# A change to a kernel

A Trainium2 kernel in Tile. Each change is traced through the code before it is run; then its result is given, and at the end why.

## The inputs

From the reference program:

~~~python
D_MODEL = 2048
BATCH = 1
SEQ = 512
DEPTH = 1
DEC_BATCH = 8
DEC_SEQ = 8
PAST_LEN = 4096
PAGE_SIZE = 128
LRU_WIDTH = D_MODEL // 2
SC_WIDTH = D_MODEL - LRU_WIDTH
LRU_HEADS = 16
LRU_HEAD_DIM = LRU_WIDTH // LRU_HEADS
LRU_CONV = 4
LRU_C = 8.0
SC_GROUPS = 16
SC_CONV = 3
IN_COLS = 2 * LRU_WIDTH + 3 * SC_WIDTH
PEER_HEADS = 8
N_KEYS = 128
N_EXPERTS = N_KEYS * N_KEYS
PEER_TOPK = 16
QUERY_DIM = 256
HALF_DIM = QUERY_DIM // 2
PEER_BLOCK = 128
EPS = 1e-6
kernel_name = "hymba_rglru_shortconv_peer_adaln_step"
_drawn_inputs = setup_inputs
def setup_inputs(seed: int = 0) -> dict:
    key = jax.random.key(seed)
    ks = jax.random.split(key, 32)
    f32 = jnp.float32
    nrm = lambda k, shape, s: jax.random.normal(k, shape, f32) * s
    d = D_MODEL
    a0 = jax.random.uniform(ks[20], (DEPTH, LRU_WIDTH), f32, 0.9, 0.999)
    sig = a0 ** (1.0 / LRU_C)
    return {
        "x_prompt": nrm(ks[0], (BATCH, SEQ, d), 1.0),
        "x_sample": nrm(ks[1], (DEC_BATCH, DEC_SEQ, d), 1.0),
        "c_prompt": nrm(ks[2], (BATCH, d), 1.0),
        "c_sample": nrm(ks[3], (DEC_BATCH, d), 1.0),
        "state_lru_h": nrm(ks[4], (DEPTH, DEC_BATCH, LRU_WIDTH), 0.5),
        "state_lru_conv": nrm(ks[5], (DEPTH, DEC_BATCH, LRU_CONV - 1, LRU_WIDTH), 1.0),
        "state_sconv": nrm(ks[6], (DEPTH, DEC_BATCH, SC_CONV - 1, SC_WIDTH), 1.0),
        "w_ada": nrm(ks[7], (DEPTH, d, 6 * d), 0.3 * d ** -0.5),
        "b_ada": nrm(ks[8], (DEPTH, 6 * d), 0.01),
        "norm1_g": 1.0 + nrm(ks[9], (DEPTH, d), 0.02),
        "norm2_g": 1.0 + nrm(ks[10], (DEPTH, d), 0.02),
        "w_in": nrm(ks[11], (DEPTH, d, IN_COLS), d ** -0.5),
        "lru_conv_w": nrm(ks[12], (DEPTH, LRU_CONV, LRU_WIDTH), LRU_CONV ** -0.5),
        "lru_conv_b": nrm(ks[13], (DEPTH, LRU_WIDTH), 0.01),
        "lru_wa": nrm(ks[14], (DEPTH, LRU_HEADS, LRU_HEAD_DIM, LRU_HEAD_DIM), LRU_HEAD_DIM ** -0.5),
        "lru_ba": nrm(ks[15], (DEPTH, LRU_WIDTH), 0.01),
        "lru_wx": nrm(ks[16], (DEPTH, LRU_HEADS, LRU_HEAD_DIM, LRU_HEAD_DIM), LRU_HEAD_DIM ** -0.5),
        "lru_bx": nrm(ks[17], (DEPTH, LRU_WIDTH), 0.01),
        "lru_lambda": jnp.log(sig / (1.0 - sig)),
        "sconv_w": nrm(ks[18], (DEPTH, SC_CONV, SC_WIDTH), SC_CONV ** -0.5),
        "gnorm_lru_g": 1.0 + nrm(ks[19], (DEPTH, LRU_WIDTH), 0.02),
        "gnorm_sc_g": 1.0 + nrm(ks[21], (DEPTH, SC_WIDTH), 0.02),
        "w_out": nrm(ks[22], (DEPTH, d, d), d ** -0.5),
        "peer_wq": nrm(ks[23], (DEPTH, d, PEER_HEADS * QUERY_DIM), d ** -0.5),
        "peer_sub_keys": nrm(ks[24], (DEPTH, 2, N_KEYS, HALF_DIM), HALF_DIM ** -0.5),
        "peer_u": nrm(ks[25], (DEPTH, N_EXPERTS, d), d ** -0.5),
        "peer_v": nrm(ks[26], (DEPTH, N_EXPERTS, d), 0.3),
        "final_g": 1.0 + nrm(ks[27], (d,), 0.02),
    }
def setup_inputs(seed=0):
    import zlib
    import numpy as np
    out = dict(_drawn_inputs(seed))
    spreads = {}
    factors = {'norm2_g': 42.897,
     'lru_ba': 30.896,
     'lru_bx': 8.0,
     'gnorm_lru_g': 92.943,
     'gnorm_sc_g': 87.816,
     'final_g': 22.396}
    for name, (base, spread) in spreads.items():
        noise = np.random.default_rng([zlib.crc32(name.encode()), seed]).standard_normal(out[name].shape)
        drawn = base * np.exp(spread * noise) if base else spread * noise
        out[name] = __import__('jax').numpy.asarray(drawn.astype(out[name].dtype))
    for name, factor in factors.items():
        out[name] = (out[name] * factor).astype(out[name].dtype)
    return out
~~~

## The kernel

This version passes the check below. Parts that the changes do not touch are left out, as marked.

~~~python
from contextlib import ExitStack
import concourse.bass as bass
from concourse import mybir
F32 = mybir.dt.float32
F32R = mybir.dt.float32r
I32 = mybir.dt.int32
U32 = mybir.dt.uint32
AF = mybir.ActivationFunctionType
ALU = mybir.AluOpType
AX = mybir.AxisListType
PSUM = bass.MemoryType.PSUM
DRAM = bass.MemoryType.DRAM
D = 2048
KD = 16
NP = 512
NB = 8
NS = 8
T = NP + NB * NS
HT = T // 2
NCTX = 1 + NB
W = 1024
KW = 8
EPS = 1e-6
NEG = -3.0e38
NA = 448
NG = T - NA
GS = 4
LEAD = 1
TC = 64
NCH = NA // TC
CH = 1024
RB = 4
EARLY = 16
SHARE = 4
OPS = 2
NE = 128
TK = 16
HD = 8
C_BADA = 0
C_N1 = 96
C_N2 = 112
# ... lines 42 to 47 left out
C_GN = 216
C_FG = 232
C_ALL = 248
def r32(ap):
    return ap.bitcast(F32)
def build(ctx, tc, A, O, dbg=None):
    nc = tc.nc
    V, S, PE, G = nc.vector, nc.scalar, nc.tensor, nc.gpsimd
    const = ctx.enter_context(tc.tile_pool(name="const", bufs=1))
    hp = ctx.enter_context(tc.tile_pool(name="hp", bufs=1))
    ws = ctx.enter_context(tc.tile_pool(name="ws", bufs=1))
    dr = ctx.enter_context(tc.tile_pool(name="dr", bufs=1, space=DRAM))
    def dump(name, ap):
        if dbg is not None and name in dbg:
            nc.sync.dma_start(dbg[name], ap)
    cols = const.tile([128, C_ALL], F32, name="cols")
    nc.sync.dma_start(cols, A["cols"])
    ones = const.tile([128, 128], F32, name="ones")
# ... lines 66 to 69 left out
    G.iota(iota, pattern=[[1, 128]], base=0, channel_multiplier=0, allow_small_or_imprecise_dtypes=True)
    rowi = const.tile([128, 1], F32, name="rowi")
    G.iota(rowi, pattern=[[0, 1]], base=0, channel_multiplier=1, allow_small_or_imprecise_dtypes=True)
    ident = const.tile([128, 128], F32, name="ident")
    V.tensor_scalar(ident, iota, rowi, None, op0=ALU.is_equal)
    def col(c, n):
        return cols[:, c:c + n]
# ... lines 77 to 80 left out
    def stream_w(src, nm, share=8):
        his, los = [], []
        for hf in range(2):
            raw = ws.tile([128, 8, 128], F32, name=f"raw_{nm}_{hf}", tag="wraw", bufs=2)
            nc.sync.dma_start(raw, src[:, 8 * hf:8 * hf + 8, :])
            hi = ws.tile([128, 8, 128], F32R, name=f"whi_{nm}_{hf}", tag="whi", bufs=2)
            S.activation(hi, raw, AF.Copy)
            lo = ws.tile([128, 8, 128], F32R, name=f"wlo_{nm}_{hf}", tag="wlo", bufs=2)
            lo_engine(share).tensor_sub(lo, raw, r32(hi))
            his.append(hi)
            los.append(lo)
        return his, los
    def mm3(outs, his, los, movs):
        for k in range(KD):
            wh, wl = his[k // 8][:, k % 8, :], los[k // 8][:, k % 8, :]
            for st, pick in ((wh, 0), (wh, 1), (wl, 0)):
                first = k == 0 and st is wh and pick == 0
# ... lines 98 to 107 stand in the diff
        V.tensor_mul(t, t, out)
        V.tensor_scalar(t, t, -0.5, 1.5, op0=ALU.mult, op1=ALU.add)
        V.tensor_mul(out, out, t)
    ATILES = [(i, min(128, NA - i)) for i in range(0, NA, 128)]
    BTILES = [(i, min(128, NG - i)) for i in range(0, NG, 128)]
    hhi = hp.tile([128, KD * T], F32R, name="hhi")
    hlo = hp.tile([128, KD * T], F32R, name="hlo")
    x1d = dr.tile([128, KD, T], F32, name="x1d")
    mods = {}
    p1 = ExitStack()
    c1 = p1.enter_context(tc.tile_pool(name="c1", bufs=1))
    big = p1.enter_context(tc.tile_pool(name="big", bufs=1))
    adap = p1.enter_context(tc.tile_pool(name="adap", bufs=3))
    wk = p1.enter_context(tc.tile_pool(name="wk", bufs=1))
    pp = p1.enter_context(tc.tile_pool(name="pp", bufs=2, space=PSUM))
    pa = p1.enter_context(tc.tile_pool(name="pa", bufs=1, space=PSUM))
    pst = p1.enter_context(tc.tile_pool(name="pst", bufs=2, space=PSUM))
    ct = c1.tile([128, KD, NCTX], F32, name="ct")
    nc.sync.dma_start(ct, A["ct"])
    sel = c1.tile([128, NCTX], F32, name="sel")
# ... lines 128 to 182 stand in the diff
        return m[:, k, 1:NCTX, None].to_broadcast([128, NB, NS])
    def s4(ap):
# ... lines 185 to 230 stand in the diff
    nc.sync.dma_start(cst, A["st_c"])
    sst = c1.tile([128, KW, NB, 2], F32, name="sst")
    nc.sync.dma_start(sst, A["st_s"])
    gw = []
    for n in ("lru_wa", "lru_wx"):
# ... lines 236 to 238 left out
    hb = c1.tile([128, 16], F32, name="hb")
    V.tensor_scalar(hb, col(C_BA, 16), 0.5, None, op0=ALU.mult)
# ... lines 241 to 246 left out
    S.activation(t0, t0, AF.Exp, scale=-1.0)
    V.tensor_scalar(t1, t0, 2.0, None, op0=ALU.add)
# ... lines 249 to 255 left out
    V.tensor_mul(t2, t2, t0)
    V.tensor_scalar(sp, lam, -1.0, 0.0, op0=ALU.mult, op1=ALU.max)
    V.scalar_tensor_tensor(sp, t2, 2.0, sp, op0=ALU.mult, op1=ALU.add)
    m2sp = c1.tile([128, KW], F32, name="m2sp")
    V.tensor_scalar(m2sp, sp, -2.0, None, op0=ALU.mult)
# ... lines 261 to 268 stand in the diff
    LX = 3 + NP + NB * (3 + NS)
    LN = LX - 3
    SO = 3 + NP
    LC = 2 + NP + NB * (2 + NS)
    LM = LC - 2
    CO = 2 + NP
    NX = NP - HT
    def smp(ap, off, w, a, b):
        return ap[:, off:off + NB * (w + NS)].rearrange("p (b s) -> p b s", s=w + NS)[:, :, a:b]
    st_h = c1.tile([128, KW, NCTX], F32, name="o_st_h")
# ... lines 279 to 288 stand in the diff
        S.activation(xp[:, 3 + HT:3 + NP], p[:, 1, :NX], AF.Copy)
# ... lines 290 to 301 stand in the diff
                pg = pst.tile([128, 512], F32, name=f"pg{i}_{hc}_{q}", tag="st")
# ... lines 303 to 309 stand in the diff
        V.tensor_scalar(e[:, n], tr[:, n], -1.0, 1.0, op0=ALU.mult, op1=ALU.add)
        V.reciprocal(e[:, n], e[:, n])
        V.scalar_tensor_tensor(e[:, n], tr[:, n], 2.0, e[:, n], op0=ALU.mult, op1=ALU.mult)
        V.tensor_scalar(a[:, n], e[:, n], 1.0, None, op0=ALU.add)
        V.scalar_tensor_tensor(e[:, n], e[:, n], 2.0, e[:, n], op0=ALU.add, op1=ALU.mult)
        S.activation(e[:, n], e[:, n], AF.Sqrt, scale=-1.0)
        V.scalar_tensor_tensor(u[:, n], ti[:, n], 1.0, xc[:, n], op0=ALU.add, op1=ALU.mult)
# ... lines 317 to 323 stand in the diff
        hs[i] = h
    def gate(i, p):
        yg = wk.tile([128, T], F32, name=f"yg{i}", tag="yg", bufs=2)
        S.activation(yg.rearrange("p (a b) -> p a b", a=2), p[:, :, :HT], AF.Gelu_apprx_tanh)
        V.tensor_mul(o[:, i, :NP], hs[i][:, :NP], yg[:, :NP])
        V.tensor_mul(s3(o[:, i, NP:]), smp(hs[i], SO, 3, 0, 8), s3(yg[:, NP:]))
# ... lines 330 to 334 left out
    def sc_x(i, p):
        c = sc_t[i]
        cx = wk.tile([128, LC], F32, name=f"cx{i}", tag="xp", bufs=2)
# ... lines 338 to 344 left out
        cv = wk.tile([128, LC], F32, name=f"cv{i}", tag="xc", bufs=2)
        w = lambda k: cols[:, C_SW + k * KW + i:C_SW + k * KW + i + 1]
        V.tensor_scalar(cv[:, :LM], cx[:, :LM], w(0), None, op0=ALU.mult)
        for k in range(1, 3):
            V.scalar_tensor_tensor(cv[:, :LM], cx[:, k:k + LM], w(k), cv[:, :LM], op0=ALU.mult, op1=ALU.add)
        sc_t[i] = cv
    def sc_b(i, p):
        cv = sc_t[i]
        j = KW + i
# ... lines 354 to 392 stand in the diff
        xk = wk.tile([128, T], F32, name=f"xk{k}", tag="yg", bufs=2)
        nc.sync.dma_start(xk, A["xt"][:, k, :])
        V.scalar_tensor_tensor(x1[:, k, :HT], p[:, 0, :HT], g1[:, k, 0:1], xk[:, :HT], op0=ALU.mult, op1=ALU.add)
        V.scalar_tensor_tensor(x1[:, k, HT:NP], p[:, 1, :NX], g1[:, k, 0:1], xk[:, HT:NP], op0=ALU.mult, op1=ALU.add)
# ... lines 397 to 412 stand in the diff
    p1.close()
    if dbg is not None and dbg.get("stop") == 1:
        return
    ps2 = ctx.enter_context(tc.tile_pool(name="ps2", bufs=1, space=PSUM))
    def pbank(tag, nm, bufs):
        return ps2.tile([128, 512], F32, name=nm, tag=tag, bufs=bufs)
    actp = ctx.enter_context(tc.tile_pool(name="actp", bufs=3))
    p2 = ExitStack()
    rt = p2.enter_context(tc.tile_pool(name="rt", bufs=1))
    p2q = ExitStack()
    keys = rt.tile([128, 2, 128], F32, name="keys")
    nc.sync.dma_start(keys, A["keys"])
    i16 = rt.tile([128, TK], F32, name="i16")
# ... lines 426 to 433 stand in the diff
        topv[kind, i] = rt.tile([128, HD, TK], F32, name=f"topv{kind}{i}")
        isel[kind, i] = rt.tile([128, 2, HD * TK], F32, name=f"isel{kind}{i}")
    rq = p2q.enter_context(tc.tile_pool(name="rq", bufs=1))
    def top16(vals, idx, src):
        V.max(vals[:, 0:8], src)
# ... lines 439 to 444 left out
    def route_head(h, qt, kind, i, o_, n):
        r = rows(kind, n)
        nm = f"{kind}{i}_{h}"
        base = o_ + (NA if kind == "B" else 0)
        pc = pbank("g", f"sc{nm}", 2)
        for p in range(2):
            lhs = qt[p][:, base:base + n]
            if r != n:
                lhs = lhs[:, None, :].to_broadcast([128, r // n, n])
# ... lines 454 to 476 left out
    def softmax(kind, i, n):
# ... lines 478 to 483 left out
        V.tensor_reduce(sm[:r], t[:r], axis=AX.X, op=ALU.add)
        V.reciprocal(sm[:r], sm[:r])
        V.tensor_tensor(t[:r], t[:r], sm[:r, :, None].to_broadcast([r, HD, TK]), op=ALU.mult)
    for h in range(HD):
        qt = []
# ... lines 489 to 498 stand in the diff
    gidx, gwt, nslot = [], [], []
    NH = D // CH
    for i, (o_, n) in enumerate(BTILES):
        softmax("B", i, n)
        ns = HD * TK * n // 128
# ... lines 504 to 519 left out
    for i, (o_, n) in enumerate(ATILES):
# ... lines 521 to 523 left out
        for j, src in enumerate(srcs):
# ... lines 525 to 527 left out
    for c in range(NCH):
        stg = rg.tile([128, 128, TC], F32, name=f"stg{c}", tag="stg", bufs=2)
        for b in range(TC // 4):
            pg = pbank("g", f"G{c}_{b}", 2)
# ... lines 532 to 540 left out
        nc.sync.dma_start(gd[c], stg)
    def u_tile(i):
        his, los = stream_w(A["ut"][i], f"u{i}")
        pu = pbank("u", f"pu{i}", 2)
        mm3([pu[:, :NA]], his, los, [movA])
# ... lines 546 to 553 stand in the diff
    accB = [accp.tile([128, D], F32, name=f"accB{i}") for i in range(len(BTILES))]
    ep = ctx.enter_context(tc.tile_pool(name="ep", bufs=1))
    identr = ep.tile([128, 128], F32R, name="identr")
    V.tensor_copy(identr, ident)
    ctx.enter_context(tc.manual_schedule())
    fetches, uses = [], []
    def gather_tile(i):
        o_, n = BTILES[i]
        ns = nslot[i]
        st, rows_ = {}, {}
        def start():
            h2t = ep.tile([128, D], F32, name=f"h2t{i}", tag="h2t", bufs=1)
            for k in range(KD):
# ... lines 567 to 573 stand in the diff
                if k % 4 == 3:
                    S.activation(h2t[:, (k - 3) * 128:(k + 1) * 128], pt, AF.Copy)
            V.memset(accB[i], 0.0)
            st["h2t"] = h2t
            st["dots"] = ep.tile([128, NH, ns], F32, name=f"dots{i}", tag="dots", bufs=1)
            st["w"] = ep.tile([128, ns], F32, name=f"gw{i}", tag="gw", bufs=1)
        def fetch(tab, j, hf):
            row = ep.tile([128, CH], F32, name=f"g{tab}{i}_{j}_{hf}", tag="row", bufs=RB)
# ... lines 582 to 584 left out
        def dot(j, hf):
            row = rows_.pop(("u", j, hf))
# ... lines 587 to 594 left out
        def add(j, hf):
            row = rows_.pop(("v", j, hf))
# ... lines 597 to 617 left out
    def gather_to(frac):
        n = min(len(uses), int(frac * len(uses)))
        while gu[0] < n:
            while gf[0] < min(len(fetches), gu[0] + RB):
                fetches[gf[0]]()
# ... lines 623 to 635 stand in the diff
    parts, gsb, ahl, acts, later = {}, {}, {}, {}, []
# ... lines 637 to 658 stand in the diff
        parts[n] = (hi, lo)
    def load_g(g):
        if g < NGR and g not in gsb:
            t = ep.tile([128, NCH, GS * TC], F32, name=f"gsb{g}", tag="gsb", bufs=2)
            nc.sync.dma_start(t, gd[:, :, g * GS:(g + 1) * GS, :].rearrange("c p i t -> p c (i t)"))
            gsb[g] = t
    def weigh_act(i, act):
        g, j = divmod(i, GS)
        V.tensor_tensor(act.rearrange("p (c t) -> p c t", t=TC), act.rearrange("p (c t) -> p c t", t=TC),
                        gsb[g][:, :, j * TC:(j + 1) * TC], op=ALU.mult)
        def rest():
            hi = ep.tile([128, NA], F32R, name=f"ahi{i}", tag="ahi", bufs=GS + LEAD)
            lo = ep.tile([128, NA], F32R, name=f"alo{i}", tag="alo", bufs=GS + LEAD)
            split(hi, lo, act)
            ahl[i] = (hi, lo)
        later.append(rest)
    def run_later():
        while later:
            later.pop(0)()
    g2 = mods[5]
# ... lines 679 to 685 stand in the diff
        for kk in range(8):
            k = 8 * c + kk
            for a, (st, mv) in enumerate(((hi, 0), (hi, 1), (lo, 0))):
                PE.matmul(pu[:, :NA], st[:, kk, :], movA[mv](k), start=k == 0 and a == 0, stop=k == KD - 1 and a == 2)
        run_later()
        if c == 1:
            act = actp.tile([128, NA], F32, name=f"act{i}", tag="act")
# ... lines 693 to 709 stand in the diff
            if g == 0:
                V.tensor_copy(ak, pv[:, :NA])
            elif g < NGR - 1:
                V.tensor_add(ak, ak, pv[:, :NA])
            if g == NGR - 2:
                xk = ep.tile([128, NA], F32, name=f"xf{k}", tag="xf", bufs=2)
                nc.sync.dma_start(xk, x1d[:, k, :NA])
                V.scalar_tensor_tensor(ak, ak, g2[:, k, 0:1], xk, op0=ALU.mult, op1=ALU.add)
            if g == NGR - 1:
                V.scalar_tensor_tensor(ak, pv[:, :NA], g2[:, k, 0:1], ak, op0=ALU.mult, op1=ALU.add)
                sq = ep.tile([128, NA], F32, name=f"sqf{k}", tag="row", bufs=RB)
                S.activation(sq, ak, AF.Square)
                S.activation(ak, ak, AF.Copy, scale=cols[:, C_FG + k:C_FG + k + 1])
                if k == 0:
                    fin["psa"] = pbank("u", "psa", 2)
                later.append(lambda sq=sq, k=k: PE.matmul(fin["psa"][:, :NA], ones, sq, start=k == 0, stop=k == KD - 1))
    def finish_b():
        x2b = ep.tile([128, KD, NG], F32, name="x2b", tag="h2t", bufs=1)
        nc.sync.dma_start(x2b, x1d[:, :, NA:])
        selB = {}
        for i, (o_, n) in enumerate(BTILES):
            selB[i] = ident
            if n != 128:
                sb = ep.tile([128, n], F32, name=f"selB{i}", tag="row", bufs=RB)
                V.tensor_copy(sb, ident[:, :n])
                for q in range(1, 128 // n):
# ... lines 736 to 776 stand in the diff
            v_piece(n, it_[1], it_[2])
# ... lines 778 to 786 stand in the diff
def layout(inp):
    import numpy as np
    c = np.ascontiguousarray
    def pk(v):
        return v.reshape(-1, 128).T
    def wt(w):
        return c(w.reshape(KD, 128, -1, 128).transpose(2, 1, 0, 3))
    x = np.concatenate([inp["x_prompt"].reshape(NP, D), inp["x_sample"].reshape(NB * NS, D)], 0)
    cc = np.concatenate([inp["c_prompt"], inp["c_sample"]], 0)
    cols = np.concatenate([pk(inp[n].reshape(-1)) for n in (
# ... lines 797 to 799 left out
    return {
# ... lines 801 to 808 left out
        "lru_wx": c(inp["lru_wx"][0].reshape(KW, 2, 64, 64).transpose(1, 2, 0, 3).reshape(128, KW, 64)),
        "st_h": c(inp["state_lru_h"][0].reshape(NB, KW, 128).transpose(2, 1, 0)),
        "st_c": c(inp["state_lru_conv"][0].reshape(NB, 3, KW, 128).transpose(3, 2, 0, 1)),
        "st_s": c(inp["state_sconv"][0].reshape(NB, 2, KW, 128).transpose(3, 2, 0, 1)),
        "keys": c(inp["peer_sub_keys"][0].transpose(2, 0, 1)),
# ... lines 814 to 820 stand in the diff
    import numpy as np
    c = np.ascontiguousarray
    y = r["y"].transpose(2, 1, 0).reshape(T, D)
    h = r["o_st_h"].transpose(2, 1, 0).reshape(NCTX, W)
    cv = r["o_st_c"].transpose(2, 3, 1, 0).reshape(NCTX, 3, W)
# ... lines 826 to 829 left out
def kernel(**inputs):
# ... lines 831 to 836 left out
    A = {n: nc.dram_tensor(n, a.shape, mybir.dt.from_np(a.dtype), kind="ExternalInput").ap()
         for n, a in arrays.items()}
    O = {n.replace("o_", ""): nc.dram_tensor(n, s, F32, kind="ExternalOutput").ap() for n, s in OUTS.items()}
# ... lines 840 to 843 left out
~~~

## The check

Each version is built for the chip and then run in the instruction-level simulator with its race detector on. The run must end, and the outputs must be finite and agree with the reference within bounds. A version can fail by a data race, a semaphore race, a deadlock, NaN or inf, wrong values, a read of memory that it has not written, or a refusal by the build. The simulator fills memory that was never written with NaN and refuses most reads of bytes that still belong to an earlier tile. Tile gives a tile its slot at its first write; tiles of one tag take their slots in the order in which the code first writes them, while other ready work may be reordered; a deadlock over slots is found when the kernel is built.

## Change 1, to the kernel above

~~~diff
--- before.py
+++ after.py
@@ -98,10 +98,8 @@
                 last = k == KD - 1 and st is wl
                 for o, mv in zip(outs, movs):
                     PE.matmul(o, st, mv[pick](k), start=first, stop=last)
-    def rstd(ps_views, n, out, tmp):
-        for ps, a, b in ps_views:
-            V.tensor_scalar(tmp[0][:, a:b], ps, 1.0 / n, EPS, op0=ALU.mult, op1=ALU.add)
-        m, t = tmp
+    def rstd(out, ps, n, m, t):
+        V.tensor_scalar(m, ps, 1.0 / n, EPS, op0=ALU.mult, op1=ALU.add)
         S.activation(t, m, AF.Sqrt)
         V.reciprocal(out, t)
         V.tensor_mul(t, m, out)
@@ -128,55 +126,66 @@
     V.tensor_add(sel, ident[:, 0:NCTX], ident[:, 32:32 + NCTX])
     V.tensor_add(sel, sel, ident[:, 64:64 + NCTX])
     V.tensor_add(sel, sel, ident[:, 96:96 + NCTX])
-    th = c1.tile([128, KD, NCTX], F32, name="th")
+    cpad = c1.tile([128, KD, 32], F32, name="cpad")
+    V.memset(cpad, 0.0)
+    th = cpad[:, :, 0:NCTX]
     S.activation(th, ct, AF.Tanh, scale=0.5)
     V.tensor_scalar(th, th, 0.5, 0.5, op0=ALU.mult, op1=ALU.add)
-    cpad = c1.tile([128, KD, 32], F32, name="cpad")
-    V.memset(cpad, 0.0)
-    V.tensor_mul(cpad[:, :, 0:NCTX], th, ct)
-    def ada_section(j):
-        pm = pa.tile([128, KD, NCTX], F32, name=f"pm{j}", tag="pm")
-        for hc in range(4):
-            acc = pa.tile([128, 512], F32, name=f"ada{j}_{hc}", tag="ada")
-            for kq in range(4):
-                w = adap.tile([128, 4, 512], F32, name=f"wa{j}_{hc}_{kq}", tag="wa")
-                nc.sync.dma_start(
-                    w, A["w_ada"][kq * 512:(kq + 1) * 512,
-                                  j * D + hc * 512:j * D + (hc + 1) * 512].rearrange("(g p) c -> p g c", p=128))
-                for g in range(4):
-                    PE.matmul(acc[32 * g:32 * g + 32, :], cpad[:, 4 * kq + g, :], w[:, g, :],
-                              start=kq == 0, stop=kq == 3)
-            part = wk.tile([128, 512], F32, name=f"part{j}_{hc}", tag="part", bufs=1)
-            S.activation(part, acc, AF.Copy)
-            for s in range(4):
-                PE.matmul(pm[:, hc * 4 + s, :], part[:, s * 128:(s + 1) * 128], sel, start=True, stop=True)
-        m = (const if j == 5 else c1).tile([128, KD, NCTX], F32, name=f"mod{j}")
-        V.tensor_tensor(m, pm, col(C_BADA + j * KD, KD)[:, :, None].to_broadcast([128, KD, NCTX]), op=ALU.add)
-        mods[j] = m
-    def scale_vec(j, c):
-        V.scalar_tensor_tensor(mods[j], mods[j], 1.0, col(c, KD)[:, :, None].to_broadcast([128, KD, NCTX]),
-                               op0=ALU.add, op1=ALU.mult)
-    def sq_stats(src, k, n, ps, nm):
+    V.tensor_mul(th, th, ct)
+    pms = {}
+    def ada_mm(j, hc):
+        acc = pa.tile([128, 512], F32, name=f"ada{j}_{hc}", tag="ada")
+        for kq in range(4):
+            w = adap.tile([128, 4, 512], F32, name=f"wa{j}_{hc}_{kq}", tag="wa")
+            nc.sync.dma_start(
+                w, A["w_ada"][kq * 512:(kq + 1) * 512,
+                              j * D + hc * 512:j * D + (hc + 1) * 512].rearrange("(g p) c -> p g c", p=128))
+            for g in range(4):
+                PE.matmul(acc[32 * g:32 * g + 32, :], cpad[:, 4 * kq + g, :], w[:, g, :],
+                          start=kq == 0, stop=kq == 3)
+        part = wk.tile([128, 512], F32, name=f"part{j}_{hc}", tag="part", bufs=1)
+        S.activation(part, acc, AF.Copy)
+        pms[j, hc] = part
+    def ada_out(j, hc):
+        part = pms.pop((j, hc))
+        pm = pa.tile([128, 4, NCTX], F32, name=f"pm{j}_{hc}", tag="pm")
+        for s in range(4):
+            PE.matmul(pm[:, s, :], part[:, s * 128:(s + 1) * 128], sel, start=True, stop=True)
+        if hc == 0:
+            mods[j] = (const if j == 5 else c1).tile([128, KD, NCTX], F32, name=f"mod{j}")
+        m = mods[j][:, 4 * hc:4 * hc + 4, :]
+        def b(c):
+            return col(c + 4 * hc, 4)[:, :, None].to_broadcast([128, 4, NCTX])
+        V.tensor_tensor(m, pm, b(C_BADA + j * KD), op=ALU.add)
+        if j in (1, 4):
+            V.scalar_tensor_tensor(m, m, 1.0, b(C_N1 if j == 1 else C_N2), op0=ALU.add, op1=ALU.mult)
+    def square_sum(src, k, st, nm):
         if k == 0:
-            ps.append(wk.tile([128, T], F32, name=f"sqa_{nm}", tag="R", bufs=1))
-            S.activation(ps[2], src, AF.Square)
+            st.append(wk.tile([128, T], F32, name=f"sqa_{nm}", tag="R", bufs=1))
+            S.activation(st[0], src, AF.Square)
         else:
             sq = wk.tile([128, T], F32, name=f"sq_{nm}_{k}", tag="sq", bufs=2)
             S.activation(sq, src, AF.Square)
-            (G if k % 2 and k < n - 1 else V).tensor_add(ps[2], ps[2], sq)
-        if k == n - 1:
-            for i in range(2):
-                PE.matmul(ps[i][:, :HT], ones, ps[2][:, i * HT:(i + 1) * HT], start=True, stop=True)
-    def stat_psum(nm):
-        return [pst.tile([128, 512], F32, name=f"st_{nm}_{i}", tag="st") for i in range(2)]
-    def finish_stats(ps, n, nm):
+            (G if k % 2 and k < 7 else V).tensor_add(st[0], st[0], sq)
+    TB = [0, 128, 256, 384, T - 128]
+    def norm_stats(st, n, nm):
+        pc = pa.tile([128, len(TB)], F32, name=f"pc_{nm}", tag="pm")
+        for i, a in enumerate(TB):
+            PE.matmul(pc[:, i:i + 1], st[0][:, a:a + 128], ones[:, 0:1], start=True, stop=True)
+        c = wk.tile([128, 3, len(TB)], F32, name=f"rc_{nm}", tag="rc", bufs=1)
+        rstd(c[:, 0, :], pc, n, c[:, 1, :], c[:, 2, :])
         out = wk.tile([128, T], F32, name=f"R_{nm}", tag="R", bufs=1)
-        tmp = [wk.tile([128, T], F32, name=f"Rt_{nm}_{i}", tag="sq", bufs=2) for i in range(2)]
-        rstd([(ps[i][:, :HT], i * HT, (i + 1) * HT) for i in range(2)], n, out, tmp)
+        pr = [pst.tile([128, 512], F32, name=f"st_{nm}_{i}", tag="st") for i in range(2)]
+        for i in range(4):
+            PE.matmul(pr[0][:, i * 128:(i + 1) * 128], c[:, 0, i:i + 1].to_broadcast([128, 128]), ident,
+                      start=True, stop=True)
+        PE.matmul(pr[1][:, :64], c[:, 0, 4:5].to_broadcast([128, 128]), ident[:, 64:], start=True, stop=True)
+        S.activation(out[:, :NP], pr[0], AF.Copy)
+        S.activation(out[:, NP:], pr[1][:, :64], AF.Copy)
         return out
-    def split(hi, lo, src):
+    def split(hi, lo, src, eng=V):
         S.activation(hi, src, AF.Copy)
-        V.tensor_sub(lo, src, r32(hi))
+        eng.tensor_sub(lo, src, r32(hi))
     def ctx_b(m, k):
         if isinstance(k, slice):
             return m[:, k, 1:NCTX, None].to_broadcast([128, k.stop - k.start, NB, NS])
@@ -185,46 +194,49 @@
         return ap.rearrange("p k (b s) -> p k b s", s=NS)
     def s3(ap):
         return ap.rearrange("p (b s) -> p b s", s=NS)
-    def modulate(src, R, jscale, jshift, dst, nm):
+    hv = (hhi.rearrange("p (k t) -> p k t", t=T), hlo.rearrange("p (k t) -> p k t", t=T))
+    def modulate(src, R, jscale, jshift, k0, nk, nm):
         sc, sh = mods[jscale], mods[jshift]
-        for k in range(KD):
+        for k in range(k0, k0 + nk):
             m = wk.tile([128, NP], F32, name=f"m_{nm}_{k}", tag="sq", bufs=2)
+            hi, lo = hv[0][:, k, :NP], hv[1][:, k, :NP]
             if R is None:
                 V.tensor_scalar(m, src[:, k, :NP], sc[:, k, 0:1], sh[:, k, 0:1], op0=ALU.mult, op1=ALU.add)
-                hi, lo = dst(0, k, 0, NP), dst(1, k, 0, NP)
                 S.activation(hi, src[:, k, :NP], AF.Identity, scale=sc[:, k, 0:1], bias=sh[:, k, 0:1])
-                (G if k % 3 == 1 else V).tensor_sub(lo, m, r32(hi))
-                continue
-            V.scalar_tensor_tensor(m, src[:, k, :NP], sc[:, k, 0:1], R[:, :NP], op0=ALU.mult, op1=ALU.mult)
-            for a, b in ((0, NA), (NA, NP)) if NA < NP else ((0, NP),):
-                hi, lo = dst(0, k, a, b), dst(1, k, a, b)
-                S.activation(hi, m[:, a:b], AF.Identity, bias=sh[:, k, 0:1])
-                V.scalar_tensor_tensor(lo, m[:, a:b], sh[:, k, 0:1], r32(hi), op0=ALU.add, op1=ALU.subtract)
-        for q in range(2):
-            k8 = slice(8 * q, 8 * q + 8)
-            m = wk.tile([128, 8, NB * NS], F32, name=f"ms_{nm}_{q}", tag="part", bufs=1)
-            if R is None:
-                V.tensor_tensor(s4(m), s4(src[:, k8, NP:T]), ctx_b(sc, k8), op=ALU.mult)
+                (G if k % 2 else V).tensor_sub(lo, m, r32(hi))
             else:
-                V.tensor_mul(m, src[:, k8, NP:T], R[:, None, NP:T].to_broadcast([128, 8, NB * NS]))
-                V.tensor_tensor(s4(m), s4(m), ctx_b(sc, k8), op=ALU.mult)
-            V.tensor_tensor(s4(m), s4(m), ctx_b(sh, k8), op=ALU.add)
-            split(dst(0, k8, NP, T), dst(1, k8, NP, T), m)
+                (G if k % 3 == 1 else V).tensor_mul(m, src[:, k, :NP], R[:, :NP])
+                S.activation(hi, m, AF.Identity, bias=sh[:, k, 0:1])
+                V.scalar_tensor_tensor(lo, m, sh[:, k, 0:1], r32(hi), op0=ALU.add, op1=ALU.subtract)
+        kk = slice(k0, k0 + nk)
+        m = wk.tile([128, nk, NB * NS], F32, name=f"ms_{nm}_{k0}", tag="ms", bufs=1)
+        if R is None:
+            V.tensor_tensor(s4(m), s4(src[:, kk, NP:T]), ctx_b(sc, kk), op=ALU.mult)
+        else:
+            V.tensor_mul(m, src[:, kk, NP:T], R[:, None, NP:T].to_broadcast([128, nk, NB * NS]))
+        V.tensor_tensor(s4(m), s4(m), ctx_b(sh, kk), op=ALU.add)
+        split(hv[0][:, kk, NP:T], hv[1][:, kk, NP:T], m)
+    pe1 = ExitStack()
+    pe1.enter_context(tc.manual_schedule(engines={mybir.EngineType.PE}))
     x = big.tile([128, KD, T], F32, name="x", tag="big")
     for q in range(4):
         nc.sync.dma_start(x[:, 4 * q:4 * q + 4, :], A["xt"][:, 4 * q:4 * q + 4, :])
-    ps = stat_psum("n1")
+    st = []
     for k in range(KD):
-        sq_stats(x[:, k, :], k, KD, ps, "n1")
-    R = finish_stats(ps, D, "n1")
-    for k in range(KD):
-        (G if k % 2 else V).tensor_mul(x[:, k, :], x[:, k, :], R)
-    ada_section(0)
-    ada_section(1)
-    scale_vec(1, C_N1)
-    hv = (hhi.rearrange("p (k t) -> p k t", t=T), hlo.rearrange("p (k t) -> p k t", t=T))
-    modulate(x, None, 1, 0, lambda hl, k, a, b: hv[hl][:, k, a:b], "h")
-    dump("h", r32(hhi))
+        square_sum(x[:, k, :], k, st, "n1")
+    for hc in range(4):
+        ada_mm(0, hc)
+        ada_out(0, hc)
+        if hc == 2:
+            R = norm_stats(st, D, "n1")
+            for k in range(KD):
+                (G if k % 2 else V).tensor_mul(x[:, k, :], x[:, k, :], R)
+    for hc in range(4):
+        if hc == 3:
+            w_first = stream_w(A["w_in"][0], "x0")
+        ada_mm(1, hc)
+        ada_out(1, hc)
+        modulate(x, None, 1, 0, 4 * hc, 4, "h")
     h0 = c1.tile([128, KW, NB], F32, name="h0")
     nc.sync.dma_start(h0, A["st_h"])
     cst = c1.tile([128, KW, NB, 3], F32, name="cst")
@@ -261,8 +273,8 @@
     o = big.tile([128, KD, T], F32, name="o", tag="big")
     movs = [(lambda k, i=i: hv[0][:, k, i * HT:(i + 1) * HT], lambda k, i=i: hv[1][:, k, i * HT:(i + 1) * HT])
             for i in range(2)]
-    def project(src, nm):
-        his, los = stream_w(src, nm)
+    def project(src, nm, w=None):
+        his, los = w or stream_w(src, nm)
         p = pp.tile([128, 2, 512], F32, name=f"pp_{nm}", tag="pp")
         mm3([p[:, 0, :HT], p[:, 1, :HT]], his, los, movs)
         return p
@@ -279,10 +291,11 @@
     st_c = c1.tile([128, KW, NCTX, 3], F32, name="o_st_c")
     st_s = c1.tile([128, KW, NCTX, 2], F32, name="o_st_s")
     hs = {}
-    def lru(i, p):
-        def wt(n, b=1):
-            return wk.tile([128, LX], F32, name=f"{n}{i}", tag=n, bufs=b)
-        xp = wt("xp", 2)
+    xcs = {}
+    def wt(n, i, b=1):
+        return wk.tile([128, LX], F32, name=f"{n}{i}", tag=n, bufs=b)
+    def lru_conv(i, p):
+        xp = wt("xp", i, 2)
         V.memset(xp[:, 0:3], 0.0)
         V.tensor_copy(smp(xp, SO, 3, 0, 3), cst[:, i, :, :])
         S.activation(xp[:, 3:3 + HT], p[:, 0, :HT], AF.Copy)
@@ -290,12 +303,15 @@
         S.activation(smp(xp, SO, 3, 3, 11), s3(p[:, 1, NX:HT]), AF.Copy)
         V.tensor_copy(st_c[:, i, 0, :], xp[:, NP:NP + 3])
         V.tensor_copy(st_c[:, i, 1:, :], smp(xp, SO, 3, 8, 11))
-        xc = wt("xc", 2)
+        xc = wt("xc", i, 2)
         cw = lambda k: cols[:, C_CW + k * KW + i:C_CW + k * KW + i + 1]
         V.tensor_scalar(xc[:, :LN], xp[:, 0:LN], cw(0), cols[:, C_CB + i:C_CB + i + 1], op0=ALU.mult, op1=ALU.add)
         for k in range(1, 4):
             V.scalar_tensor_tensor(xc[:, :LN], xp[:, k:k + LN], cw(k), xc[:, :LN], op0=ALU.mult, op1=ALU.add)
-        tr, ti = wt("tr"), wt("ti")
+        xcs[i] = xc
+    def lru(i):
+        xc = xcs.pop(i)
+        tr, ti = wt("tr", i), wt("ti", i)
         hl = LN // 2
         for dst, g, hc in ((tr, gw[0], i), (ti, gw[1], KW + i)):
             for q in range(2):
@@ -303,7 +319,7 @@
                 for z in (slice(0, 64), slice(64, 128)):
                     PE.matmul(pg[z, :hl], g[z, i, :], xc[z, q * hl:(q + 1) * hl], start=True, stop=True)
                 S.activation(dst[:, q * hl:(q + 1) * hl], pg[:, :hl], AF.Tanh, scale=0.5, bias=hb[:, hc:hc + 1])
-        e = wt("e")
+        e = wt("e", i)
         a, u = tr, ti
         n = slice(0, LN)
         S.activation(tr[:, n], tr[:, n], AF.Tanh, scale=m2sp[:, i:i + 1], bias=m2sp[:, i:i + 1])
@@ -317,7 +333,7 @@
         V.scalar_tensor_tensor(u[:, n], u[:, n], 0.5, e[:, n], op0=ALU.mult, op1=ALU.mult)
         V.memset(a[:, SO - 1:SO - 1 + 11 * NB:11], 0.0)
         V.tensor_copy(u[:, SO - 1:SO - 1 + 11 * NB:11], h0[:, i, :])
-        h = wt("hs", 2)
+        h = wt("hs", i, 2)
         V.tensor_tensor_scan(h[:, n], a[:, n], u[:, n], 0.0, op0=ALU.mult, op1=ALU.add)
         V.tensor_copy(st_h[:, i, 0:1], h[:, NP - 1:NP])
         V.tensor_copy(st_h[:, i, 1:], h[:, SO + 7:SO + 8 + 11 * (NB - 1):11])
@@ -354,39 +370,58 @@
         V.tensor_mul(o[:, j, :HT], p[:, 0, :HT], cv[:, :HT])
         V.tensor_mul(o[:, j, HT:NP], p[:, 1, :NX], cv[:, HT:NP])
         V.tensor_mul(s3(o[:, j, NP:]), s3(p[:, 1, NX:HT]), smp(cv, CO, 2, 0, 8))
+    todo = [(j, hc) for j in (2, 4, 3) for hc in range(4)] + [(5, 0), (5, 1)]
+    pend, tick = [], [0]
+    def ada_turn():
+        tick[0] += 1
+        if tick[0] % 3 == 0:
+            for a in pend:
+                ada_out(*a)
+            pend.clear()
+            if tick[0] >= 6 and todo and todo[0][0] != 5:
+                pend.append(todo.pop(0))
+                ada_mm(*pend[0])
     for i in range(KW + 1):
         if i < KW:
-            lru(i, project(A["w_in"][i], f"x{i}"))
+            lru_conv(i, project(A["w_in"][i], f"x{i}", w_first if i == 0 else None))
+            ada_turn()
         if i > 0:
             gate(i - 1, project(A["w_in"][KW + i - 1], f"y{i - 1}"))
-        if i in (1, 3, 5):
-            ada_section(2 + i // 2)
-    scale_vec(4, C_N2)
-    ps = stat_psum("g0")
+            ada_turn()
+        if i < KW:
+            lru(i)
+    st = []
     for i in range(KW):
-        sq_stats(o[:, i, :], i, KW, ps, "g0")
-    R0 = finish_stats(ps, W, "g0")
+        square_sum(o[:, i, :], i, st, "g0")
     for i in range(KW):
         sc_c(i, project(A["w_in"][24 + i], f"c{i}"))
+        ada_turn()
+        if i == 0:
+            R = norm_stats(st, W, "g0")
+            st = []
+            for k in range(KW):
+                V.scalar_tensor_tensor(o[:, k, :], o[:, k, :], cols[:, C_GN + k:C_GN + k + 1], R, op0=ALU.mult, op1=ALU.mult)
         sc_x(i, project(A["w_in"][32 + i], f"s{i}"))
+        ada_turn()
         sc_b(i, project(A["w_in"][16 + i], f"b{i}"))
+        ada_turn()
+        square_sum(o[:, KW + i, :], i, st, "g1")
+    while todo:
+        a = todo.pop(0)
+        ada_mm(*a)
+        ada_out(*a)
+    for k in range(KW):
+        split(hv[0][:, k, :], hv[1][:, k, :], o[:, k, :], G if k % 2 else V)
+    R = norm_stats(st, W, "g1")
+    for k in range(KW, KD):
+        V.scalar_tensor_tensor(o[:, k, :], o[:, k, :], cols[:, C_GN + k:C_GN + k + 1], R, op0=ALU.mult, op1=ALU.mult)
+        split(hv[0][:, k, :], hv[1][:, k, :], o[:, k, :], G if k % 3 == 1 else V)
     nc.sync.dma_start(O["st_h"], st_h)
     nc.sync.dma_start(O["st_c"], st_c)
     nc.sync.dma_start(O["st_s"], st_s)
     dump("o", o)
-    def group_norm(g, R):
-        for i in range(KW):
-            k = g * KW + i
-            m = wk.tile([128, T], F32, name=f"gn_{k}", tag="sq", bufs=2)
-            V.scalar_tensor_tensor(m, o[:, k, :], cols[:, C_GN + k:C_GN + k + 1], R, op0=ALU.mult, op1=ALU.mult)
-            split(hv[0][:, k, :], hv[1][:, k, :], m)
-    group_norm(0, R0)
-    ps = stat_psum("g1")
-    for i in range(KW):
-        sq_stats(o[:, KW + i, :], i, KW, ps, "g1")
-    group_norm(1, finish_stats(ps, W, "g1"))
     x1 = big.tile([128, KD, T], F32, name="x1", tag="big")
-    ps = stat_psum("n2")
+    st = []
     g1 = mods[2]
     for k in range(KD):
         p = project(A["w_out"][k], f"o{k}")
@@ -397,16 +432,16 @@
         V.tensor_tensor(s3(x1[:, k, NP:]), s3(p[:, 1, NX:HT]), ctx_b(g1, k), op=ALU.mult)
         V.tensor_add(x1[:, k, NP:], x1[:, k, NP:], xk[:, NP:])
         nc.sync.dma_start(x1d[:, k, :], x1[:, k, :])
-        sq_stats(x1[:, k, :], k, KD, ps, "n2")
-    ada_section(5)
-    R = finish_stats(ps, D, "n2")
-    h2a = [h[:, :KD * NA].rearrange("p (k t) -> p k t", t=NA) for h in (hhi, hlo)]
-    h2b = [h[:, KD * NA:].rearrange("p (k t) -> p k t", t=NG) for h in (hhi, hlo)]
-    def dst2(hl, k, a, b):
-        if a >= NA:
-            return h2b[hl][:, k, a - NA:b - NA]
-        return h2a[hl][:, k, a:b]
-    modulate(x1, R, 4, 3, dst2, "h2")
+        square_sum(x1[:, k, :], k, st, "n2")
+        S.activation(x1[:, k, :NP], x1[:, k, :NP], AF.Copy, scale=mods[4][:, k, 0:1])
+        V.tensor_tensor(s3(x1[:, k, NP:]), s3(x1[:, k, NP:]), ctx_b(mods[4], k), op=ALU.mult)
+    for hc in (2, 3):
+        ada_mm(5, hc)
+        ada_out(5, hc)
+    R = norm_stats(st, D, "n2")
+    pe1.close()
+    for q in range(4):
+        modulate(x1, R, 4, 3, 4 * q, 4, "h2")
     dump("x1", x1)
     dump("h2", r32(hhi))
     dump("h2l", r32(hlo))
@@ -426,8 +461,7 @@
     V.tensor_copy(i16, iota[:, :TK])
     gd = dr.tile([NCH, 128, 128, TC], F32, name="gd")
     actd = dr.tile([max(EARLY, 1), 128, NA], F32, name="actd")
-    movA = (lambda k: h2a[0][:, k, :], lambda k: h2a[1][:, k, :])
-    movB = (lambda k: h2b[0][:, k, :], lambda k: h2b[1][:, k, :])
+    movA = (lambda k: hv[0][:, k, :NA], lambda k: hv[1][:, k, :NA])
     tiles = [("B", i, o_, n) for i, (o_, n) in enumerate(BTILES)] + [("A", i, o_, n) for i, (o_, n) in enumerate(ATILES)]
     topv, isel = {}, {}
     for kind, i, o_, n in tiles:
@@ -489,10 +523,10 @@
         for p in range(2):
             his, los = stream_w(A["wq"][2 * h + p], f"q{h}{p}")
             pqa, pqb = pbank("u", f"qa{h}{p}", 2), pbank("v", f"qb{h}{p}", 3)
-            mm3([pqa[:, :NA], pqb[:, :NG]], his, los, [movA, movB])
+            mm3([pqa[:, :HT], pqb[:, :HT]], his, los, movs)
             q = rq.tile([128, T], F32, name=f"qt{h}{p}", tag=f"qt{p}", bufs=HD)
-            S.activation(q[:, :NA], pqa[:, :NA], AF.Copy)
-            S.activation(q[:, NA:], pqb[:, :NG], AF.Copy)
+            S.activation(q[:, :HT], pqa[:, :HT], AF.Copy)
+            S.activation(q[:, HT:], pqb[:, :HT], AF.Copy)
             qt.append(q)
         for kind, i, o_, n in tiles:
             route_head(h, qt, kind, i, o_, n)
@@ -546,8 +580,9 @@
         act = actp.tile([128, NA], F32, name=f"act{i}", tag="act")
         S.activation(act, pu[:, :NA], AF.Gelu_apprx_tanh)
         return act
-    for i in range(EARLY):
-        nc.sync.dma_start(actd[i], u_tile(i))
+    early = {(m + 1) * NE // EARLY - 1: m for m in range(EARLY)}
+    for i, m in early.items():
+        nc.sync.dma_start(actd[m], u_tile(i))
     p2.close()
     accp = ctx.enter_context(tc.tile_pool(name="accp", bufs=1))
     acc = accp.tile([128, KD, NA], F32, name="acc")
@@ -567,7 +602,7 @@
                 if k % 4 == 0:
                     pt = pbank("misc", f"ht{i}_{k}", 1)
                 for q in range(2):
-                    lhs = h2b[q][:, k, o_:o_ + n]
+                    lhs = hv[q][:, k, NA + o_:NA + o_ + n]
                     if n != 128:
                         lhs = lhs[:, None, :].to_broadcast([128, 128 // n, n])
                     PE.matmul(pt[:, (k % 4) * 128:(k % 4 + 1) * 128], lhs, identr, start=q == 0, stop=q == 1)
@@ -623,13 +658,13 @@
                 gf[0] += 1
             uses[gu[0]]()
             gu[0] += 1
-    NHOLE = KD * NG // 1024
+    NHOLE = 2 if NG >= 128 else 0
     VP = 1024 // GS
     NGR = NE // GS
     items, done = [], 0
     for g in range(NGR):
         while done < min(NE, (g + 1) * GS + LEAD):
-            items += [("L", done)] if done < EARLY else [("U", done, 0), ("U", done, 1)]
+            items += [("L", done)] if done in early else [("U", done, 0), ("U", done, 1)]
             done += 1
         items += [("V", g, c) for c in range(D // VP)]
     stream = [it_ for it_ in items if it_[0] != "L"]
@@ -637,22 +672,20 @@
     def slot(hl, n, nm):
         s = n % (2 + NHOLE)
         if s < 2:
-            t = ws.tile([128, 1024], F32R, name=f"{nm}_{n}", tag="whi" if hl == 0 else "wlo", bufs=2)
-            return t
-        a = KD * NA + (s - 2) * 1024
-        return (hhi, hlo)[hl][:, a:a + 1024]
+            return ws.tile([128, 8, 128], F32R, name=f"{nm}_{n}", tag="whi" if hl == 0 else "wlo", bufs=2)
+        return hv[hl][:, 8 * (s - 2):8 * (s - 2) + 8, NA:NA + 128]
     def prep(n):
         if n >= len(stream):
             return
         kind, i, c = stream[n]
         if n % 3 == 2:
-            raw = ep.tile([128, 1024], F32, name=f"raw{n}", tag="raw2", bufs=1)
+            raw = ep.tile([128, 8, 128], F32, name=f"raw{n}", tag="raw2", bufs=1)
         else:
-            raw = ws.tile([128, 1024], F32, name=f"raw{n}", tag="wraw", bufs=2)
+            raw = ws.tile([128, 8, 128], F32, name=f"raw{n}", tag="wraw", bufs=2)
         if kind == "U":
-            nc.sync.dma_start(raw.rearrange("p (k e) -> p k e", k=8), A["ut"][i][:, 8 * c:8 * c + 8, :])
+            nc.sync.dma_start(raw, A["ut"][i][:, 8 * c:8 * c + 8, :])
         else:
-            nc.sync.dma_start(raw.rearrange("p (j c) -> p j c", j=GS), A["vt"][i, c])
+            nc.sync.dma_start(raw, A["vt"][i, c])
         hi, lo = slot(0, n, "xhi"), slot(1, n, "xlo")
         S.activation(hi, raw, AF.Copy)
         lo_engine(SHARE).tensor_sub(lo, raw, r32(hi))
@@ -679,7 +712,7 @@
     SP = NP - NA
     fin = {}
     def u_half(n, i, c):
-        hi, lo = (t.rearrange("p (k e) -> p k e", k=8) for t in parts.pop(n))
+        hi, lo = parts.pop(n)
         if c == 0:
             fin["pu"] = pbank("u", f"pu{i}", 2)
         pu = fin["pu"]
@@ -693,17 +726,16 @@
             S.activation(act, pu[:, :NA], AF.Gelu_apprx_tanh)
             weigh_act(i, act)
     def v_piece(n, g, c):
-        hi, lo = (t.rearrange("p (j c) -> p j c", j=GS) for t in parts.pop(n))
+        hi, lo = parts.pop(n)
         if g * GS + GS - 1 not in ahl:
             run_later()
         for q in range(VP // 128):
             k = c * (VP // 128) + q
-            z = slice(q * 128, (q + 1) * 128)
             pv = pbank("v", f"pv{g}_{k}", 3)
             for j in range(GS):
                 ah, al = ahl[g * GS + j]
                 for a, (st, mv) in enumerate(((hi, ah), (hi, al), (lo, ah))):
-                    PE.matmul(pv[:, :NA], st[:, j, z], mv, start=j == 0 and a == 0, stop=j == GS - 1 and a == 2)
+                    PE.matmul(pv[:, :NA], st[:, j * (VP // 128) + q, :], mv, start=j == 0 and a == 0, stop=j == GS - 1 and a == 2)
             if q == 0:
                 run_later()
             ak = acc[:, k, :]
@@ -736,41 +768,56 @@
                     V.tensor_add(sb, sb, ident[:, q * n:(q + 1) * n])
                 selB[i] = sb
         psb = pbank("misc", "psb", 1)
-        for k in range(KD):
-            pb = pbank("g", f"pb{k}", 2)
-            for i, (o_, n) in enumerate(BTILES):
-                PE.matmul(pb[:, o_:o_ + n], accB[i][:, k * 128:(k + 1) * 128], selB[i], start=True, stop=True)
-            xb = x2b[:, k, :]
-            if SP:
-                V.scalar_tensor_tensor(xb[:, :SP], pb[:, :SP], g2[:, k, 0:1], xb[:, :SP], op0=ALU.mult, op1=ALU.add)
-            t = ep.tile([128, NB * NS], F32, name=f"tb{k}", tag="tb", bufs=2)
-            V.tensor_tensor(s3(t), s3(pb[:, SP:NG]), ctx_b(g2, k), op=ALU.mult)
-            V.tensor_add(xb[:, SP:], xb[:, SP:], t)
-            sq = ep.tile([128, NG], F32, name=f"sqb{k}", tag="row", bufs=RB)
-            S.activation(sq, xb, AF.Square)
-            S.activation(xb, xb, AF.Copy, scale=cols[:, C_FG + k:C_FG + k + 1])
-            PE.matmul(psb[:, :NG], ones, sq, start=k == 0, stop=k == KD - 1)
+        yield
+        sqs = {}
+        for k in range(KD + 1):
+            if k < KD:
+                pb = pbank("g", f"pb{k}", 2)
+                for i, (o_, n) in enumerate(BTILES):
+                    PE.matmul(pb[:, o_:o_ + n], accB[i][:, k * 128:(k + 1) * 128], selB[i], start=True, stop=True)
+                xb = x2b[:, k, :]
+                if SP:
+                    V.scalar_tensor_tensor(xb[:, :SP], pb[:, :SP], g2[:, k, 0:1], xb[:, :SP], op0=ALU.mult, op1=ALU.add)
+                t = ep.tile([128, NB * NS], F32, name=f"tb{k}", tag="tb", bufs=2)
+                V.tensor_tensor(s3(t), s3(pb[:, SP:NG]), ctx_b(g2, k), op=ALU.mult)
+                V.tensor_add(xb[:, SP:], xb[:, SP:], t)
+                sqs[k] = ep.tile([128, NG], F32, name=f"sqb{k}", tag="row", bufs=RB)
+                S.activation(sqs[k], xb, AF.Square)
+                S.activation(xb, xb, AF.Copy, scale=cols[:, C_FG + k:C_FG + k + 1])
+            if k:
+                PE.matmul(psb[:, :NG], ones, sqs.pop(k - 1), start=k == 1, stop=k == KD)
+            yield
         R, m, t = (ep.tile([128, NG], F32, name=f"Rb{j}", tag="row", bufs=RB) for j in range(3))
-        rstd([(psb[:, :NG], 0, NG)], D, R, (m, t))
+        rstd(R, psb[:, :NG], D, m, t)
+        yield
         V.tensor_tensor(x2b, x2b, R[:, None, :].to_broadcast([128, KD, NG]), op=ALU.mult)
         nc.sync.dma_start(O["y"][:, :, NA:], x2b)
     for g in range(2):
         load_g(g)
     PRE = 3
-    for n in range(PRE):
-        prep(n)
+    ahead = [0, 0]
+    def prep_to(n):
+        while ahead[0] < len(items) and ahead[1] <= n:
+            it_ = items[ahead[0]]
+            ahead[0] += 1
+            if it_[0] == "L":
+                i = it_[1]
+                acts[i] = actp.tile([128, NA], F32, name=f"actr{i}", tag="act")
+                nc.sync.dma_start(acts[i], actd[early[i]])
+            else:
+                prep(ahead[1])
+                ahead[1] += 1
     n, last_g = 0, len(stream) - 3 * (D // VP)
+    fb = finish_b()
     for it_ in items:
         if it_[0] == "L":
-            act = actp.tile([128, NA], F32, name=f"actr{it_[1]}", tag="act")
-            nc.sync.dma_start(act, actd[it_[1]])
-            weigh_act(it_[1], act)
+            weigh_act(it_[1], acts.pop(it_[1]))
             run_later()
             continue
-        prep(n + PRE)
+        prep_to(n + PRE)
         gather_to((n - 2) / last_g)
-        if n == last_g + 4:
-            finish_b()
+        if n >= last_g + 3:
+            next(fb, None)
         if it_[0] == "U":
             u_half(n, it_[1], it_[2])
         else:
@@ -778,9 +825,11 @@
             if it_[2] == 0:
                 load_g(it_[1] + 2)
         n += 1
+    for _ in fb:
+        pass
     run_later()
     R, m, t = (ep.tile([128, NA], F32, name=f"Rf{j}", tag="row", bufs=RB) for j in range(3))
-    rstd([(fin["psa"][:, :NA], 0, NA)], D, R, (m, t))
+    rstd(R, fin["psa"][:, :NA], D, m, t)
     for k in range(KD):
         (G if k % 3 == 2 else V).tensor_mul(acc[:, k, :], acc[:, k, :], R)
         nc.sync.dma_start(O["y"][:, k, :NA], acc[:, k, :])
@@ -814,7 +863,7 @@
         "ut": c(u.reshape(128, 128, KD, 128).transpose(0, 3, 2, 1)),
         "u": c(u),
         "v": c(inp["peer_v"][0]),
-        "vt": c(inp["peer_v"][0].reshape(NE // GS, GS, 128, D * GS // 1024, 1024 // GS).transpose(0, 3, 2, 1, 4)),
+        "vt": c(inp["peer_v"][0].reshape(NE // GS, GS, 128, D * GS // 1024, 1024 // GS).transpose(0, 3, 2, 1, 4).reshape(NE // GS, D * GS // 1024, 128, 8, 128)),
     }
 OUTS = {"y": (128, KD, T), "o_st_h": (128, KW, NCTX), "o_st_c": (128, KW, NCTX, 3), "o_st_s": (128, KW, NCTX, 2)}
 def unlayout(r):
~~~

### Trace

1. Hunks in order.
 - `rstd`: takes one view plus m and t.
 - Ada: `th` becomes a view of `cpad`. `ada_section` splits into `ada_mm` (tags "ada", "wa", "part") and `ada_out` (tag "pm", a quarter of `mods[j]`, scale folded in for j = 1 and 4).
 - Stats: `square_sum` (tags "R", "sq"). `norm_stats` uses a [128, 5] PSUM tile of tag "pm", SBUF "rc", and two "st" banks.
 - `modulate`: works on k ranges through `hv`, with new tag "ms".
 - `pe1`: manual PE order up to `pe1.close()`. `w_first` is loaded early.
 - `lru` is cut into `lru_conv` and `lru`. New: `todo`, `pend`, `tick`, `ada_turn`, and the flush `while todo`.
 - Group norm is done in place in `o`; `x1` is prescaled by `mods[4]`.
 - Queries are split at HT; `early` is a dict; hole slots are strided views of `hv`; `vt` is reshaped.
 - `finish_b` is a generator; `prep_to` also loads acts.

2. `rstd`: m = ps/n + EPS, t = Sqrt(m), out = 1/t, then the Newton lines. In `norm_stats` the three are disjoint rows of `rc`; at the end they are separate "row" tiles. No operand changes meaning.

3. `cpad`: memset to 0, Tanh of `ct` into columns 0..8, affine, then `V.tensor_mul(th, th, ct)`. Columns 9..31 stay 0, and each matmul writes 32 rows of its own quadrant. `start=kq == 0` comes once per quadrant g. The clear covers bank × written quadrant, so the four chains do not clear each other.

4. `norm_stats`: `TB = [0,128,256,384,T-128]` = 448 for the last. The column for a=448 holds tokens 448..575, one per partition. The return matmul uses `ident[:, 64:]`, picking partitions 64..127 = tokens 512..575 into 64 columns. `out[:, NP:]` has 64 columns, so this matches. For i < 4, sum over p of c[p,i]·ident[p,n] gives c[n,i] on every partition. The five starts in one "pm" bank each clear bits, but every one is a single overwriting matmul; nothing accumulates.

5. PSUM in phase 1: "pp" is 2 × 2 banks, "ada" 1, "pm" 1, "st" 2. That makes 8 of 8.

6. Can PE program order block on slots at the start? `ada_mm(0,0)` writes "ada" and part; `ada_out(0,0)` reads part and fills "pm", which V drains. At hc 2, `norm_stats` takes "pm" after pm0_2 is drained. "R" is reused by `out` only after the five column matmuls have read `st[0]`, and those precede it. `w_first` takes both halves of "whi"/"wlo", and nothing else streams before project x0. No cycle appears there.

7. `modulate(x, None, 1, 0, 4*hc, 4, "h")` reads `mods[1]` quarter hc, written by `ada_out(1,hc)` just before, and `mods[0]`, whose four quarters came from the first loop. Every byte has a writer.

8. Now the scheduled sections: `todo` is (2,0..3), (4,0..3), (3,0..3), (5,0), (5,1). `ada_turn` acts only at `tick[0] % 3 == 0`; it first calls `ada_out` for `pend`, then, if `tick[0] >= 6` and the head is not section 5, pops one entry and runs only `ada_mm`.
 - Calls: in `for i in range(KW + 1)`, one for each i < 8 and one for each i > 0, so 16. In the second loop there are three for each of 8 trips, so 24. Total 40.
 - Tick 3: pend is empty and 3 < 6, nothing popped. Tick 6: (2,0). Tick 9: out (2,0), mm (2,1). Tick 18: out (2,3), mm (4,0). Tick 30: out (4,3), mm (3,0). Tick 36: out (3,1), mm (3,2). Tick 39: out (3,2), mm (3,3).
 - Tick 40: 40 % 3 = 1, nothing happens.

9. Is the remaining `pend = [(3,3)]` flushed elsewhere? After the loop, `while todo:` pops (5,0) and (5,1) only, since (3,3) has already left `todo`. Later comes `for hc in (2, 3)` with section 5. No printed line reads `pend` outside `ada_turn`, and the unprinted lines are unchanged ones that predate these names. So `ada_out(3, 3)` is never called; `pms[3, 3]` stays in the dict. part3_3 has no reader, so its single "part" slot can pass to part5_0 without a deadlock.

10. Consequence: `mods[3]` is a [128, 16, 9] tile of c1 created at `ada_out(3,0)`. Its quarters 0..2 are written, k = 0..11. Quarter 3, `mods[3][:, 12:16, :]`, has no writer. After `pe1.close()`, `modulate(x1, R, 4, 3, 4*q, 4, "h2")` with q = 3 sets `sh = mods[3]` and runs k = 12..15. `S.activation(hi, m, AF.Identity, bias=sh[:, k, 0:1])` reads column 12 first, and `ctx_b(sh, kk)` reads contexts 1..8 as well. These bytes were never written under this tile, on every schedule. As NaN they would pass into `hv`, every query and every later output.

11. Are the earlier users of delayed sections served? `mods[2]` is complete at tick 18, `mods[4]` at tick 30, both ahead of the w_out loop. `mods[5]` gets quarters 0, 1 in the flush and 2, 3 after the loop. Only section 3 lacks a part.

12. In-place group norm: first-half `o[:, k]` is scaled after the `square_sum` reads of "g0". Splits to `hv` follow the last w_in projection in program order, so Tile's tracking places them after its reads. `x1` is scaled after both its DMA to `x1d` and its square.

13. Second phase. Queries at HT = 288 use `movs`, and q columns are filled 0..287 and 288..575. The hole view `hv[hl][:, 8*(s-2):..., NA:NA+128]` is [128, 8, 128], with T - NA = 128, and s - 2 is 0 or 1, inside 16 chunks. The `vt` flattening of (j, 256) to (8, 128) makes row j·2 + q, matching `st[:, j * (VP // 128) + q, :]`.

14. `early` is {7:0, 15:1, ..., 127:15}, so 16 stored tiles, and `actd` has 16. `prep_to(0+3)` prepares pieces 0..3. An "L" item is loaded before the piece after it is prepared, which is ahead of its `acts.pop`. Tag "act" has three slots, each drained by `split`.

15. `finish_b` starts at n ≥ last_g + 3, leaving 21 calls for 19 yields, and `for _ in fb` covers the rest. Its R, m, t hold three of four "row" slots, and m and t free up after `rstd`, so the following sqf tiles find slots.

16. Weighing: one fault is certain and independent of timing, the missing `ada_out(3, 3)`. The kernel is expected to stop at the h2 modulation, where k = 12 reads shift values that no instruction wrote. NaN is the symptom of the same read, so the unwritten read ranks first. No build refusal or slot cycle was found ahead of it.

Verdict before the run: it reads memory that it has not written, or goes out of bounds (chance of passing: 3 in 100).

### Result

The version read memory that it had not written, or went out of bounds.

~~~text
RuntimeError: Attempt to read data for sbuf tensor mod3_5084 (id: 447) accessed memory that's uninitialized
~~~

## Trying a fix

Steps 8 to 10 found this fault. The message's mod3 is `mods[3]`, whose quarter 3 lacks its `ada_out(3, 3)`. 5084 and 447 are identifiers. The repair must drain `pend` before `ada_mm(5, 0)` takes the single "part" slot.

~~~diff
--- before.py
+++ after.py
@@ -407,4 +407,7 @@
         ada_turn()
         square_sum(o[:, KW + i, :], i, st, "g1")
+    for a in pend:
+        ada_out(*a)
+    pend.clear()
     while todo:
         a = todo.pop(0)
~~~

The flush writes columns 12 to 15 of `mods[3]` before the h2 modulation. It adds no tile kind: "pm" is drained by V, and "part" is read before part5_0. Near the end two sqf tiles of tag "row" can await their matmuls when `finish_b` reaches `rstd`, and R, m and t make five for four slots. PE can run those matmuls without R, so this looks safe. Chance of passing: 83 in 100.

The patched version passed the check.

The run confirms that emitting the pending output cures the fault, and that nothing after the old stop fails, the "row" tiles near the end included; the patched version was not run on a chip. The patch gives up no part of the change, though quarter (3,3) gets its output after call 40, one call behind the call that issued its matmuls, where the other quarters get it three calls behind. Lowering `tick[0] >= 6` to 3 would also serve by count: last pop at tick 36, output at 39 (not run).

## Why change 1 failed

The deciding rule comes from the check: a read of memory that was never written is refused. Before the change `ada_section(j)` was called whole, and its one add covered all of `m`, so no section could be left with a part unwritten.

A chip would be harmed too: by the code, no instruction fills that shift, so leftover bytes would enter the last four chunks of h2 and through them the queries (not run).

The trace in hindsight. The forecast before the first run was right. Steps 8 to 10 decided it, and they hold. Step 9's remark that the unprinted lines cannot touch `pend` is an inference, but a sound one, since the name is new in this diff. The failing run left the execution of the code of steps 13 to 15 untested, though its build had already found no slot deadlock there; the patched version ran through it and passed. Step 15 counts only R, m and t against four "row" slots and leaves out the sqf tiles whose matmuls still wait in `later`; the pass shows that this did no harm.

To carry over. When a loop is turned into a deferred two-stage queue driven by a call counter, count the calls and check that the final drain empties the pending list as well as the work list, before the first reader of the result and before the next user of the slot that the pending entry holds.
